# A change to a kernel

A Trainium2 kernel in Tile for eight cores. Each change is traced through the code before it is run; then its result is given, and at the end why.

## The inputs

From the reference program:

~~~python
D_MODEL = 2048
BATCH = 1
SEQ = 256
DEPTH = 1
CHUNK = 64
H_A = 8
DK_A = 128
DV_A = 128
D_A = H_A * DK_A
H_B = 8
DH_B = 128
D_B = H_B * DH_B
N_PAST_CHUNKS = 8
BAND = N_PAST_CHUNKS + 1
REL_FUTURE = CHUNK - 1
REL_PAST = 2 * CHUNK - 1
N_REL = REL_FUTURE + REL_PAST + 1
D_FF = -(-8 * D_MODEL // (3 * 256)) * 256
N_IN = 4 * D_A + 3 * D_B + 2 * D_MODEL
EPS = 1e-6
kernel_name = "hybrid_hgrn2_chunkattn_gated_block"
_drawn_inputs = setup_float32
def setup_float32(seed: int = 0) -> dict:
    key = jax.random.key(0)
    ks = jax.random.split(key, 16)
    f32 = jnp.float32
    def nrm(k, shape, scale):
        return jax.random.normal(k, shape, f32) * scale
    return {
        "x": nrm(ks[0], (BATCH, SEQ, D_MODEL), 1.0),
        "w_in": nrm(ks[1], (DEPTH, D_MODEL, N_IN), D_MODEL ** -0.5),
        "b_gate": nrm(ks[2], (DEPTH, 2 * D_MODEL), 0.02),
        "norm_mix": 1.0 + nrm(ks[3], (DEPTH, D_MODEL), 0.02),
        "norm_ffn": 1.0 + nrm(ks[4], (DEPTH, D_MODEL), 0.02),
        "hgrn_lb_logits": nrm(ks[5], (DEPTH + 1, D_A), 0.5),
        "hgrn_out_gain": 1.0 + nrm(ks[6], (DEPTH, D_A), 0.02),
        "q_gain": 1.0 + nrm(ks[7], (DEPTH, DH_B), 0.02),
        "k_gain": 1.0 + nrm(ks[8], (DEPTH, DH_B), 0.02),
        "rel_bias": nrm(ks[9], (DEPTH, H_B, N_REL), 0.1),
        "w_proj_a": nrm(ks[10], (DEPTH, D_A, D_MODEL), D_A ** -0.5),
        "w_proj_b": nrm(ks[11], (DEPTH, D_B, D_MODEL), D_B ** -0.5),
        "w_out": nrm(ks[12], (DEPTH, D_MODEL, D_MODEL), D_MODEL ** -0.5),
        "w_ffn_in": nrm(ks[13], (DEPTH, D_MODEL, 2 * D_FF), D_MODEL ** -0.5),
        "w_ffn_out": nrm(ks[14], (DEPTH, D_FF, D_MODEL), D_FF ** -0.5),
    }
def setup_float32(seed=0):
    import zlib
    import numpy as np
    out = dict(_drawn_inputs(seed))
    spreads = {}
    factors = {'b_gate': 8.0,
     'norm_mix': 5.508,
     'norm_ffn': 16.623,
     'hgrn_lb_logits': 2.881,
     'hgrn_out_gain': 7.943,
     'q_gain': 8.0,
     'k_gain': 8.0,
     'rel_bias': 24.472}
    for name, (base, spread) in spreads.items():
        noise = np.random.default_rng([zlib.crc32(name.encode()), seed]).standard_normal(out[name].shape)
        drawn = base * np.exp(spread * noise) if base else spread * noise
        out[name] = __import__('jax').numpy.asarray(drawn.astype(out[name].dtype))
    for name, factor in factors.items():
        out[name] = (out[name] * factor).astype(out[name].dtype)
    return out
def setup_inputs():
    return {k: jnp.asarray(v).astype(jnp.bfloat16) for k, v in setup_float32(0).items()}
~~~

## The kernel

This version passes the check below.

~~~python
import numpy as np
import ml_dtypes
from concourse import bass, mybir
ACT = mybir.ActivationFunctionType
OP = mybir.AluOpType
BF = mybir.dt.bfloat16
F32 = mybir.dt.float32
I32 = mybir.dt.int32
AX = mybir.AxisListType
GROUPS = [list(range(8))]
EIGHT = ("core_a", "core_b", "hbm")
EPS = 1e-6
D = 2048
KT = 16
FH = 704
DEPTH = 4
SYNC = mybir.DependencyInfo(mybir.DependencyClass.Sync, mybir.DependencyReason.DATA)
LEVELS = (128, 64, 32, 16, 8, 4, 2, 1)
C_ID, C_J, C_MASK, C_BLK = 0, 128, 256, 448
def input_shard_spec():
    return {
        "norm_ffn": (None, EIGHT),
        "hgrn_lb_logits": (None, EIGHT),
        "hgrn_out_gain": (None, EIGHT),
        "rel_bias": (None, EIGHT, None),
        "w_proj_a": (None, None, EIGHT),
        "w_proj_b": (None, None, EIGHT),
        "w_out": (None, None, EIGHT),
        "w_ffn_out": (None, None, EIGHT),
    }
def _constants():
    c = np.zeros((128, 576), np.float32)
    c[:, C_ID : C_ID + 128] = np.eye(128)
    c[:, C_J : C_J + 128] = np.eye(128)[::-1]
    s = (np.arange(128) % 32)[:, None]
    t = np.arange(32)[None, :]
    for j, b in enumerate((16, 8, 4, 2, 1)):
        ok = (s // (2 * b) == t // (2 * b)) & (s % (2 * b) < b) & (t % (2 * b) >= b)
        c[:, C_MASK + 32 * j : C_MASK + 32 * j + 32] = ok
    c[:, C_MASK + 160 : C_MASK + 192] = s == t
    c[:, C_BLK : C_BLK + 128] = (np.arange(128)[:, None] // 32) == (np.arange(128)[None, :] // 32)
    return c.astype(ml_dtypes.bfloat16)
def kernel(tc, ins, outs):
    nc = tc.nc
    V, S, P, T, Q = nc.vector, nc.scalar, nc.gpsimd, nc.tensor, nc.sync
    out = outs[0]
    consts = nc.inline_tensor(_constants(), name="consts_tab")
    relx = nc.dram_tensor("relx", [384], BF)
    with (
        tc.sbuf_pool(name="sb", bufs=1) as sb,
        tc.psum_pool(name="psA", bufs=4) as psA,
        tc.psum_pool(name="psB", bufs=4) as psB,
        tc.manual_schedule(engines={mybir.EngineType.PE, mybir.EngineType.SP, mybir.EngineType.DVE, mybir.EngineType.Activation, mybir.EngineType.Pool}),
    ):
        def bank(pool=psA):
            return pool.tile([128, 512], F32, name="bank", tag="bank")
        def bankb():
            return bank(psB)
        def tl(shape, dt, name, tag=None):
            return sb.tile(shape, dt, name=name, tag=tag or name)
        cst = tl([128, 576], BF, "cst")
        zid = tl([128, 384], BF, "zid")
        ones = tl([128, 1], BF, "ones")
        ident = cst[:, C_ID : C_ID + 128]
        anti = cst[:, C_J : C_J + 128]
        mask = cst[:, C_MASK : C_MASK + 192]
        blk = cst[:, C_BLK : C_BLK + 128]
        w_fq = tl([128, 2, KT, 128], BF, "w_fq", "s_fq")
        w_qk = tl([128, KT, 256], BF, "w_qk", "s_b")
        w_ig = tl([128, KT, 256], BF, "w_ig", "s_ig")
        w_v = tl([128, 1, KT, 128], BF, "w_v")
        w_g = tl([128, KT, 512], BF, "w_g", "s_g")
        w_pa = tl([128, 8, 256], BF, "w_pa")
        w_pb = tl([128, 8, 256], BF, "w_pb")
        w_o = tl([128, KT, 256], BF, "w_o")
        w_fhi = tl([128, KT, 2, 320], BF, "w_fhi")
        w_half = tl([128, KT, 2, 64], BF, "w_half", "s_half")
        w_flo = tl([128, KT, 2, 384], BF, "w_flo")
        x_own = tl([128, 2, 256], BF, "x_own")
        x_sb = tl([128, 2, D], BF, "x_sb", "s_x")
        hT = tl([128, KT, 256], BF, "hT", "s_h")
        rmix = tl([16, 128], BF, "rmix")
        rows = tl([16, 128], BF, "rows")
        gmix = tl([128, 16], F32, "gmix")
        cols = tl([128, 16], F32, "cols")
        onesf = tl([128, 256], F32, "onesf")
        mhalf = tl([128, 4], F32, "mhalf")
        V.memset(rows[:], 0.0)
        V.memset(mhalf[:], -0.5)
        V.memset(onesf[:], 1.0)
        V.memset(ones[:], 1.0)
        V.memset(zid[:], 0.0)
        def rpow(dst, src):
            P.tensor_scalar(dst, src, EPS, None, OP.add)
            P.tensor_tensor(dst, dst, mhalf[:, 0 : src.shape[-1]], OP.pow)
        snd = [tl([128, 8, 2, 128], BF, "snd_qk", "s_y"), tl([128, 8, 2, 128], BF, "snd_ig", "s_yB")]
        for t in snd:
            V.memset(t[:], 0.0)
        order = []
        def load(dst, src, after=None):
            i = Q.dma_start(out=dst, in_=src).ins
            for dep in ([order[-DEPTH].name] if len(order) >= DEPTH else []) + ([after.name] if after else []):
                tc.add_manual_dep(i, dep, SYNC, reason="load order")
            order.append(i)
            return i
        Q.dma_start(out=rmix[:], in_=ins["norm_mix"][0, :].rearrange("(k p) -> k p", p=128))
        Q.dma_start(out=cst[:, 0:128], in_=consts[:, 0:128])
        for h in range(2):
            for c in range(2):
                Q.dma_start(out=x_sb[:, h, 1024 * c : 1024 * c + 1024], in_=ins["x"][0, 128 * h : 128 * h + 128, 1024 * c : 1024 * c + 1024])
        tc.keep_in_program_order(S.preload_act_table_set("exp_and_others"))
        P.dma_start(out=rows[6:8], in_=ins["hgrn_lb_logits"][:, :])
        P.dma_start(out=rows[8:9], in_=ins["q_gain"][:, :])
        P.dma_start(out=rows[9:10], in_=ins["k_gain"][:, :])
        P.dma_start(out=rows[0:2], in_=ins["norm_ffn"][0, :].rearrange("(k p) -> k p", p=128))
        pid_q = nc.sync.partition_id()
        pid_p = nc.gpsimd.partition_id()
        slot_s = (nc.scalar.partition_id() % 4) * 2
        slot_v = (nc.vector.partition_id() % 4) * 2
        from_v = nc.vector.partition_id() // 2
        rel_row = tl([1, 384], BF, "rel_row")
        gain_bc = tl([128, 128], BF, "gain_bc")
        for j in range(2):
            P.dma_start(
                out=rows[2 + 2 * j : 4 + 2 * j],
                in_=ins["b_gate"][0, bass.ds(pid_p * 256 + D * j, 256)].rearrange("(k p) -> k p", p=128),
            )
        P.dma_start(out=rel_row[:, 64:255], in_=ins["rel_bias"][0, :, :])
        P.dma_start(out=cst[:, 128:576], in_=consts[:, 128:576])
        P.dma_start(out=gain_bc[:], in_=ins["hgrn_out_gain"][0, :].partition_broadcast(128))
        wi = ins["w_in"][0].rearrange("(k p) n -> p k n", p=128)
        def load_heads(dst, ty):
            for k in range(0, KT, 4):
                load(dst[:, k : k + 4], wi[:, k : k + 4, bass.ds(pid_q * 128 + 1024 * ty, 128)])
        def load_pair(dst, c0):
            for k in range(0, KT, 4):
                load(dst[:, k : k + 4], wi[:, k : k + 4, bass.ds(pid_q * 256 + c0, 256)])
        load_pair(w_qk, 4096)
        load_heads(w_fq[:, 0], 1)
        load_heads(w_fq[:, 1], 0)
        load_pair(w_ig, 2048)
        load_heads(w_v[:, 0], 6)
        for k in range(0, KT, 4):
            for j in range(2):
                load(
                    w_g[:, k : k + 4, 256 * j : 256 * j + 256],
                    wi[:, k : k + 4, bass.ds(pid_q * 256 + 7168 + D * j, 256)],
                )
        def load_proj():
            for w, nm in ((w_pb, "w_proj_b"), (w_pa, "w_proj_a")):
                for k in range(0, 8, 4):
                    load(w[:, k : k + 4], ins[nm][0].rearrange("(k p) n -> p k n", p=128)[:, k : k + 4])
        def load_out(after):
            for k in range(0, KT, 4):
                load(w_o[:, k : k + 4], ins["w_out"][0].rearrange("(k p) n -> p k n", p=128)[:, k : k + 4], after if k == 0 else None)
        wf = ins["w_ffn_in"][0].rearrange("(k p) n -> p k n", p=128)
        def load_ffn(hi, ks, after):
            t, c0, w = (w_fhi, 384, 320) if hi else (w_flo, 0, 384)
            n = ks.step
            for k in ks:
                for u in range(2):
                    load(t[:, k : k + n, u], wf[:, k : k + n, bass.ds(pid_q * FH + 5632 * u + c0, w)], after)
                    after = None
        load_proj()
        pc = bankb()
        T.matmul(pc[:, 0:16], rmix[:], ident[0:16, 0:16], start=True, stop=True)
        V.tensor_copy(gmix[:], pc[:, 0:16])
        ss = tl([128, 2], F32, "ss")
        rstd = tl([128, 2], F32, "rstd")
        junk = tl([128, D], BF, "junk", "s_E")
        diag = tl([128, 256], F32, "diag")
        R = tl([128, 256], F32, "R")
        hbg = tl([128, 4], F32, "hbg")
        lb = tl([128, 8], F32, "lb")
        qk = tl([128, 1], F32, "qk")
        G = tl([128, 256], BF, "G")
        c1, c2, c4, nc4 = (lb[:, i : i + 1] for i in (2, 3, 4, 5))
        def square(h):
            S.activation(junk[:], x_sb[:, h], ACT.Square, scale=D**-0.5, accum_out=ss[:, h : h + 1])
        for h in range(2):
            if h == 0:
                square(0)
            for g4 in range(4):
                pt = bank()
                for j in range(4):
                    k = 4 * g4 + j
                    T.matmul(pt[:, 128 * j : 128 * j + 128], x_sb[:, h, 128 * k : 128 * k + 128], ident, start=True, stop=True)
                if h == 1 and g4 % 2 == 1:
                    for j in range(4):
                        k = 4 * g4 + j
                        S.activation(hT[:, k, 128 * h : 128 * h + 128], pt[:, 128 * j : 128 * j + 128], ACT.Copy, scale=gmix[:, k : k + 1])
                else:
                    V.tensor_tensor(
                        hT[:, 4 * g4 : 4 * g4 + 4, 128 * h : 128 * h + 128],
                        pt[:].rearrange("p (k t) -> p k t", k=4),
                        gmix[:, 4 * g4 : 4 * g4 + 4].unsqueeze(2).to_broadcast([128, 4, 128]),
                        OP.mult,
                    )
        square(1)
        V.tensor_copy(zid[:, 128:256], ident)
        trow = tl([1, 128], BF, "trow")
        srow = tl([1, 128], BF, "srow")
        V.memset(trow[:], 0.0)
        V.memset(trow[:, 0:64], 1.0)
        V.memset(srow[:], 0.0)
        V.memset(srow[:, 64:128], -1e30)
        rpow(rstd[:], ss[:])
        P.tensor_copy(x_own[:], x_sb[:, :, bass.ds(pid_p * 256, 256)])
        def tables():
            T.matmul(pc[:, 16:32], rows[:], ident[0:16, 0:16], start=True, stop=True)
            V.tensor_copy(cols[:], pc[:, 16:32])
            V.tensor_tensor(lb[:, 0:1], cols[:, 7:8], cols[:, 6:7], OP.subtract)
            S.activation(lb[:, 0:1], lb[:, 0:1], ACT.Exp)
            V.tensor_tensor(qk[:], cols[:, 8:9], cols[:, 9:10], OP.mult)
            V.tensor_scalar(hbg[:], cols[:, 2:6], 0.5, None, OP.mult)
            V.tensor_scalar(lb[:, 0:1], lb[:, 0:1], 1.0, None, OP.add)
            V.tensor_scalar(qk[:], qk[:], 128.0**-0.5, None, OP.mult)
            V.reciprocal(lb[:, 1:2], lb[:, 0:1])
            V.tensor_copy(rel_row[:, 0:64], rel_row[:, 64:65].to_broadcast([1, 64]))
            V.tensor_copy(rel_row[:, 255:384], rel_row[:, 254:255].to_broadcast([1, 129]))
            V.tensor_scalar(lb[:, 2:3], lb[:, 1:2], 0.5, 0.5, OP.mult, OP.add)
            V.tensor_scalar(lb[:, 3:4], lb[:, 1:2], -0.5, 0.5, OP.mult, OP.add)
            V.tensor_scalar(lb[:, 4:5], lb[:, 1:2], -0.25, 0.25, OP.mult, OP.add)
            V.tensor_scalar(lb[:, 5:6], lb[:, 1:2], 0.25, -0.25, OP.mult, OP.add)
            P.dma_start(out=relx[:].rearrange("(o n) -> o n", o=1), in_=rel_row[:])
            P.dma_start(out=G[:], in_=bass.AP(relx, 0, [[1, 128], [1, 256]]))
        def scale_rows():
            pR = bankb()
            for h in range(2):
                w = slice(128 * h, 128 * h + 128)
                T.matmul(pR[:, w], onesf[:, 0:128], diag[:, w], start=True, stop=True)
            S.copy(R[:], pR[:, 0:256])
        xfq = tl([128, 2, 256], F32, "xfq")
        th = tl([128, 2, 256], F32, "th")
        lf = tl([128, 256], F32, "lf")
        b = tl([128, 256], F32, "b")
        k_ = tl([128, 256], BF, "k_")
        q_ = tl([128, 256], BF, "q_")
        d = tl([128, 8, 256], F32, "d", "s_x")
        E_ = tl([128, 8, 256], BF, "E", "s_E")
        qke = tl([128, 16, 256], BF, "qke", "s_qk")
        qe, ke = qke[:, 0:8], qke[:, 8:16]
        natB = tl([128, 2, 256], BF, "natB")
        natI = tl([128, 2, 256], BF, "natI")
        natV = tl([128, 256], BF, "natV")
        def sides(ap, B):
            v = ap.rearrange("p (n w) -> p n w", w=2 * B)
            return v[:, :, 0:B], v[:, :, B : 2 * B]
        def level_diff(ls, p1, p2):
            for l in ls:
                B = LEVELS[l]
                bl, br = sides(b[:], B)
                dl, dr = sides(d[:, l], B)
                mid = bl[:, :, B - 1 : B].to_broadcast([128, 128 // B, B])
                (P if B in p1 else V).tensor_tensor(dl, mid, bl, OP.subtract)
                (P if B in p2 else V).tensor_tensor(dr, br, mid, OP.subtract)
        def level_mult(l0, l1):
            n = l1 - l0
            V.tensor_tensor(ke[:, l0:l1], E_[:, l0:l1], k_[:].unsqueeze(1).to_broadcast([128, n, 256]), OP.mult)
            V.tensor_tensor(qe[:, l0:l1], E_[:, l0:l1], q_[:].unsqueeze(1).to_broadcast([128, n, 256]), OP.mult)
        def project(w):
            p = [bank() for _ in range(2)]
            n = w.shape[-1]
            for k in range(KT):
                for h in range(2):
                    T.matmul(p[h][:, 0:n], hT[:, k, 128 * h : 128 * h + 128], w[:, k], start=k == 0, stop=k == KT - 1)
                if k % 4 == 3 and k < KT - 1:
                    yield
            result["nat"] = p
        def hgrn_front():
            V.tensor_tensor(xfq[:, 0], pfq[0][:, 0:256], R[:], OP.mult)
            S.activation(th[:, 0], xfq[:, 0], ACT.Tanh, scale=0.5)
            S.preload_act_table_set("natural_log_exp_and_others")
            S.activation(lf[:], th[:, 0], ACT.Ln, bias=c1, scale=c2)
            S.preload_act_table_set("exp_and_others")
            V.tensor_scalar(k_[:], th[:, 0], nc4, c4, OP.mult, OP.add)
            V.tensor_tensor_scan(b[:], onesf[:], lf[:], 0.0, OP.mult, OP.add)
            level_diff(range(0, 3), (32,), (32,))
            S.activation(E_[:, 0:3], d[:, 0:3], ACT.Exp)
        def hgrn_front2():
            V.tensor_tensor(xfq[:, 1], pfq[1][:, 0:256], R[:], OP.mult)
            S.activation(th[:, 1], xfq[:, 1], ACT.Tanh, scale=0.5)
            level_diff(range(3, 8), (8, 2), (16, 4))
            V.scalar_tensor_tensor(q_[:], th[:, 1], 1.0, xfq[:, 1], OP.add, OP.mult)
        def hgrn_mid():
            S.activation(E_[:, 3:6], d[:, 3:6], ACT.Exp)
            S.activation(E_[:, 6:8], d[:, 6:8], ACT.Exp)
            for l, B in enumerate(LEVELS[:3]):
                el, er = sides(E_[:, l], B)
                V.tensor_tensor(sides(ke[:, l], B)[0], el, sides(k_[:], B)[0], OP.mult)
                V.tensor_tensor(sides(qe[:, l], B)[1], er, sides(q_[:], B)[1], OP.mult)
            level_mult(3, 6)
            level_mult(6, 8)
        anchors = {}
        result = {}
        def attention():
            s4 = tl([128, 4], F32, "s4")
            r4 = tl([128, 4], F32, "r4")
            jk = tl([128, 128], BF, "jk")
            for c in range(2):
                S.activation(jk[:], natB[:, 0, 128 * c : 128 * c + 128], ACT.Square, scale=128**-0.5, accum_out=s4[:, c : c + 1])
            kk = tl([128, 2, 128], F32, "kk")
            V.scalar_tensor_tensor(kk[:].rearrange("p h c -> p (h c)"), natB[:, 1], 1.0 / 128, natB[:, 1], OP.mult, OP.mult)
            V.reduce_sum(s4[:, 2:4], kk[:], axis=AX.X)
            rpow(r4[:], s4[:])
            yield
            qn = tl([128, 4, 128], BF, "qn")
            pt = bankb()
            for c in (2, 3, 0, 1):
                V.tensor_scalar(qn[:, c], natB[:, c // 2, 128 * (c % 2) : 128 * (c % 2) + 128], r4[:, c : c + 1], None, OP.mult)
                T.matmul(pt[:, 128 * c : 128 * c + 128], qn[:, c], ident, start=True, stop=True)
            qT = tl([128, 256], BF, "qT")
            kT = tl([128, 256], BF, "kT")
            S.copy(kT[:], pt[:, 256:512])
            S.activation(qT[:], pt[:, 0:256], ACT.Copy, scale=qk[:])
            yield
            sc = bankb()
            for h, j in ((0, 0), (1, 0), (1, 1)):
                o = sc[:, 128 * (h + j) : 128 * (h + j) + 128]
                T.matmul(o, G[:, 0:128] if j == h else G[:, 128:256], anti, start=True, stop=False)
                if j == h:
                    T.matmul(o, trow[:], srow[:], start=False, stop=False)
                T.matmul(o, qT[:, 128 * h : 128 * h + 128], kT[:, 128 * j : 128 * j + 128], start=False, stop=True)
            yield
            mx = tl([128, 4], F32, "mx")
            pr = tl([128, 384], BF, "pr")
            ws = [slice(0, 128), slice(128, 384)]
            for h in range(2):
                V.reduce_max(mx[:, h : h + 1], sc[:, ws[h]], axis=AX.X)
                V.tensor_scalar(mx[:, h : h + 1], mx[:, h : h + 1], -1.0, None, OP.mult)
                S.activation(pr[:, ws[h]], sc[:, ws[h]], ACT.Exp, bias=mx[:, h : h + 1], accum_out=mx[:, 2 + h : 3 + h])
            yield
            for h in range(2):
                V.reciprocal(mx[:, 2 + h : 3 + h], mx[:, 2 + h : 3 + h])
                V.tensor_scalar(pr[:, ws[h]], pr[:, ws[h]], mx[:, 2 + h : 3 + h], None, OP.mult)
            pp = bankb()
            for c in range(3):
                T.matmul(pp[:, 128 * c : 128 * c + 128], pr[:, 128 * c : 128 * c + 128], ident, start=True, stop=True)
            pT = tl([128, 384], BF, "pT")
            S.copy(pT[:], pp[:, 0:384])
            yield
            po = bankb()
            T.matmul(po[:, 0:128], natV[:, 0:128], pT[:, 0:128], start=True, stop=True)
            T.matmul(po[:, 128:256], natV[:, 0:128], pT[:, 128:256], start=True, stop=False)
            T.matmul(po[:, 128:256], natV[:, 128:256], pT[:, 256:384], start=False, stop=True)
            ys = tl([128, 256], BF, "ysB")
            anchors["yB"] = S.activation(ys[:], po[:, 0:256], ACT.Copy, scale=0.5).ins
            result["yB"] = ys
        sc_a = bankb()
        V.memset(sc_a[:, 0:256], 0.0)
        def hgrn_scores():
            sc = sc_a
            sd = bankb()
            T.matmul(sd[:, 384:512], ke[:, 0, 0:128], qe[:, 0, 128:256], start=True, stop=True)
            for h in range(2):
                t0 = 128 * h
                T.matmul(sc[0:64, t0 + 64 : t0 + 128], ke[:, 1, t0 : t0 + 64], qe[:, 1, t0 + 64 : t0 + 128], start=True, stop=True)
                for m in range(2):
                    s0 = t0 + 64 * m
                    T.matmul(sc[64 * m : 64 * m + 32, s0 + 32 : s0 + 64], ke[:, 2, s0 : s0 + 32], qe[:, 2, s0 + 32 : s0 + 64], start=True, stop=True)
            for h in range(2):
                for m in range(4):
                    w = slice(128 * h + 32 * m, 128 * h + 32 * m + 32)
                    for j in range(6):
                        kk = ke[:, 3 + j, w] if j < 5 else k_[:, w]
                        qq = qe[:, 3 + j, w] if j < 5 else q_[:, w]
                        c = 192 * h + 32 * j
                        T.matmul(sd[32 * m : 32 * m + 32, c : c + 32], kk, qq, start=True, stop=True)
            xT = tl([128, 128], BF, "xT")
            S.copy(xT[:], sd[:, 384:512])
            yield
            mk = tl([128, 2, 6, 32], F32, "mk")
            V.tensor_tensor(
                mk[:],
                sd[:, 0:384].rearrange("p (h j t) -> p h j t", h=2, j=6),
                mask.rearrange("p (j t) -> p j t", j=6).unsqueeze(1).to_broadcast([128, 2, 6, 32]),
                OP.mult,
            )
            red = tl([128, 2, 32], F32, "red")
            V.reduce_sum(red[:], mk[:].rearrange("p h j t -> p h t j"), axis=AX.X)
            yield
            ex = tl([128, 2, 4, 32], F32, "ex")
            for h in range(2):
                V.tensor_tensor(ex[:, h], red[:, h].unsqueeze(1).to_broadcast([128, 4, 32]), blk.rearrange("p (m t) -> p m t", m=4), OP.mult)
            sT = tl([128, 2, 128], BF, "sT")
            V.tensor_tensor(sT[:], ex[:].rearrange("p h m t -> p h (m t)"), sc[:, 0:256].rearrange("p (h t) -> p h t", h=2), OP.add)
            result["xT"], result["sT"] = xT, sT
        def hgrn_out():
            xT, sT = result["xT"], result["sT"]
            po = bankb()
            T.matmul(po[:, 0:128], sT[:, 0], natI[:, 0, 0:128], start=True, stop=True)
            T.matmul(po[:, 128:256], xT[:], natI[:, 0, 0:128], start=True, stop=False)
            T.matmul(po[:, 128:256], sT[:, 1], natI[:, 0, 128:256], start=False, stop=True)
            so = tl([128, 4], F32, "so")
            jk = tl([128, 128], BF, "jk2")
            ya = tl([128, 2, 128], BF, "ya")
            for h in range(2):
                S.activation(jk[:], po[:, 128 * h : 128 * h + 128], ACT.Square, scale=128**-0.5, accum_out=so[:, h : h + 1])
            rpow(so[:, 2:4], so[:, 0:2])
            yield
            gg = result["gg"]
            py = bankb()
            for h in range(2):
                V.scalar_tensor_tensor(ya[:, h], po[:, 128 * h : 128 * h + 128], so[:, 2 + h : 3 + h], gg[:, h], OP.mult, OP.mult)
                T.matmul(py[:, 128 * h : 128 * h + 128], ya[:, h], ident, start=True, stop=True)
            ys = tl([128, 256], BF, "ysA")
            anchors["yA"] = S.activation(ys[:], py[:, 0:256], ACT.Copy, scale=0.25).ins
            result["yA"] = ys
        def gate_a():
            gg = tl([128, 2, 128], F32, "gg")
            gv = natI[:, 1].rearrange("p (h c) -> p h c", h=2)
            S.activation(gg[:], gv, ACT.Tanh, scale=0.5)
            V.scalar_tensor_tensor(gg[:], gg[:], 1.0, gv, OP.add, OP.mult)
            V.tensor_tensor(gg[:], gg[:], gain_bc[:].unsqueeze(1).to_broadcast([128, 2, 128]), OP.mult)
            result["gg"] = gg
        def gates():
            pg = [bank() for _ in range(4)]
            for k in range(KT):
                for c in range(4):
                    T.matmul(pg[c][:, 0:256], w_g[:, k, 128 * c : 128 * c + 128], hT[:, k], start=k == 0, stop=k == KT - 1)
                if k % 2 == 1 and k < KT - 1:
                    yield
            eg = tl([128, 4, 256], F32, "eg", "s_eg")
            result["eg"] = eg
            for c in range(4):
                xg = tl([128, 256], F32, f"xg{c}", ("xfq", "th")[c % 2])
                V.tensor_tensor(xg[:], pg[c][:, 0:256], R[:], OP.mult)
                S.activation(eg[:, c], xg[:], ACT.Tanh, bias=hbg[:, c : c + 1], scale=0.5)
        def run(gen, n):
            for _ in range(n):
                next(gen, None)
        rcv = [tl([128, 8, 2, 128], BF, "rcv_qk", "s_half"), tl([128, 8, 2, 128], BF, "rcv_ig", "s_eg")]
        pqk, pig, pv = project(w_qk), project(w_ig), project(w_v[:, 0])
        att, scores = attention(), hgrn_scores()
        with tc.collective(replica_groups=GROUPS, shared_outs=[t[:] for t in rcv], sems=2) as cc0:
            sems0 = list(cc0.sems)
            def swap(i, dst):
                p = result["nat"]
                pv = [t[:, 0:256].rearrange("p (a c) -> p a c", a=2) for t in p]
                S.activation(snd[i][:, bass.ds(slot_s, 2), 0], pv[0], ACT.Copy, scale=rstd[:, 0:1])
                V.tensor_scalar(snd[i][:, bass.ds(slot_v, 2), 1], pv[1], rstd[:, 1:2], None, OP.mult)
                inc = cc0.remote_dma_broadcast_einops(rcv[i][:], snd[i][:], remote_sem=sems0[i], rearrange="R p S h f -> S p R h f")
                cc0.wait_inc(sems0[i], inc, acquire=[rcv[i][:]])
            def unpack(i, dst):
                V.tensor_copy(
                    dst[:].rearrange("p (z o) hf -> p z o hf", o=1),
                    rcv[i][:].rearrange("p (z s) h f -> p z s (h f)", z=2)[:, :, bass.ds(from_v, 1)],
                )
            def heads(i, z):
                for k in range(KT):
                    T.matmul(pfq[i][:, 0:256], w_fq[:, i, k], hT[:, k], start=k == 0, stop=k == KT - 1)
                    if z and k == 7:
                        z()
            run(pqk, 4)
            swap(0, natB)
            pfq = [bank() for _ in range(2)]
            for h in range(2):
                V.tensor_scalar(diag[:, 128 * h : 128 * h + 128], ident, rstd[:, h : h + 1], None, OP.mult)
            tables()
            heads(0, scale_rows)
            hgrn_front()
            heads(1, None)
            hgrn_front2()
            unpack(0, natB)
            run(att, 1)
            run(pig, 2)
            run(att, 1)
            run(pig, 2)
            hgrn_mid()
            swap(1, natI)
            run(att, 1)
            run(scores, 1)
            run(att, 1)
            run(scores, 1)
            run(pv, 2)
            run(scores, 1)
            run(att, 1)
            run(pv, 2)
            unpack(1, natI)
        S.activation(natV[:, 0:128], result["nat"][0][:, 0:128], ACT.Copy, scale=rstd[:, 0:1])
        V.tensor_scalar(natV[:, 128:256], result["nat"][1][:, 0:128], rstd[:, 1:2], None, OP.mult)
        yA = tl([128, 8, 256], BF, "yA", "s_y")
        yB = tl([128, 8, 256], BF, "yB", "s_yB")
        mAll = [tl([128, 8, 2, 128], BF, f"mAll{h}", ("s_E", "s_x")[h]) for h in range(2)]
        gAll = tl([128, 8, 2, 256], BF, "gAll", "s_qk")
        sAll = [tl([8, 128], F32, f"sAll{h}") for h in range(2)]
        x1b = [tl([128, 2, 128], BF, f"x1b{h}") for h in range(2)]
        def proj(h):
            w = slice(128 * h, 128 * h + 128)
            pm = bank()
            for i, (wt, y) in enumerate(((w_pa, yA), (w_pb, yB))):
                for c in range(2):
                    o = pm[:, 256 * i + 128 * c : 256 * i + 128 * c + 128]
                    for k in range(8):
                        T.matmul(o, wt[:, k, 128 * c : 128 * c + 128], y[:, k, w], start=k == 0, stop=k == 7)
            m2 = tl([128, 4, 128], F32, f"m2{h}", "m2")
            V.scalar_tensor_tensor(m2[:], result["eg"][:, :, w], 1.0, pm[:].rearrange("p (c t) -> p c t", c=4), OP.add, OP.mult)
            ms = tl([128, 2, 128], BF, f"ms{h}")
            anchors[f"m{h}"] = V.tensor_tensor(ms[:], m2[:, 0:2], m2[:, 2:4], OP.add).ins
            return ms
        w2lo = tl([128, 8, 3, 256], BF, "w2lo", "s_b")
        w2hi = tl([128, 8, 2, 256], BF, "w2hi", "s_fq")
        w2h = tl([128, 4, 256], BF, "w2h", "s_ig")
        shared = [t[:] for t in (yA, yB, *mAll, *sAll)] + [gAll[:, :, :, 0:128], gAll[:, :, :, 128:256]]
        with tc.collective(replica_groups=GROUPS, shared_outs=shared, sems=8) as cc:
            sems = list(cc.sems)
            def gather(dst, src, pat="R p f -> S p R f"):
                sem = sems.pop(0)
                inc = cc.remote_dma_broadcast_einops(dst, src, remote_sem=sem, repeat=pat)
                cc.wait_inc(sem, inc, acquire=[dst])
            PAT3 = "R p c f -> S p R c f"
            ga, out_a = gates(), hgrn_out()
            run(att, 1)
            run(out_a, 1)
            gather(yB[:], result["yB"][:])
            gate_a()
            run(ga, 2)
            run(out_a, 1)
            gather(yA[:], result["yA"][:])
            load_out(None)
            load_ffn(True, range(0, KT, 2), None)
            load_ffn(False, range(0, KT, 4), None)
            run(ga, 6)
            for h in range(2):
                ms = proj(h)
                gather(mAll[h][:], ms[:], PAT3)
            def wout(h):
                px = bank()
                for e in range(2):
                    o = px[:, 128 * e : 128 * e + 128]
                    T.matmul(o, x_own[:, h, 128 * e : 128 * e + 128], ident, start=True, stop=False)
                    for k in range(KT):
                        T.matmul(o, w_o[:, k, 128 * e : 128 * e + 128], mAll[h][:, k // 2, k % 2], start=False, stop=k == KT - 1)
                pv = px[:, 0:256].rearrange("p (c t) -> p c t", c=2)
                gx = tl([128, 2, 128], BF, f"gx{h}")
                V.tensor_scalar(gx[:, 0], pv[:, 0], cols[:, 0:1], None, OP.mult)
                anchors[f"g{h}"] = V.tensor_scalar(gx[:, 1], pv[:, 1], cols[:, 1:2], None, OP.mult).ins
                gather(gAll[:, :, :, 128 * h : 128 * h + 128], gx[:], PAT3)
                sq = tl([128, 2, 128], BF, f"sq{h}", "sq")
                S.activation(sq[:], pv, ACT.Square)
                pq = bankb()
                for e in range(2):
                    T.matmul(pq[0:1, 0:128], ones[:, 0:1], sq[:, e], start=e == 0, stop=e == 1)
                sr = tl([1, 128], F32, f"sr{h}")
                S.copy(sr[:], pq[0:1, 0:128])
                gather(sAll[h][:], sr[:], "R p f -> S (R p) f")
                V.tensor_copy(x1b[h][:], pv)
                return sq
            for h in range(2):
                wout(h)
            w2d = ins["w_ffn_out"][0].rearrange("(r f) n -> r f n", r=8)
            for f in range(2):
                for q in range(0, 8, 4):
                    load(w2hi[:, q : q + 4, f], w2d[q : q + 4, 384 + 128 * f : 512 + 128 * f].rearrange("r p n -> p r n"))
            for q in range(2):
                load(w2h[64 * q : 64 * q + 64], w2d.rearrange("(a z) f n -> z f a n", z=2)[q, 640:704])
            for f in range(3):
                for q in range(0, 8, 4):
                    load(w2lo[:, q : q + 4, f], w2d[q : q + 4, 128 * f : 128 + 128 * f].rearrange("r p n -> p r n"))
        aHi = tl([128, 8, 2, 256], BF, "aHi", "s_h")
        aLo = tl([128, 8, 3, 256], BF, "aLo", "s_g")
        aH = tl([128, 8, 256], BF, "aH", "s_y")
        fAll = [tl([128, 8, n], BF, f"fAll{i}", t) for i, (n, t) in enumerate(((256, "s_x"), (128, "s_yB"), (128, "s_E")))]
        shared2 = [aH[0:64], aHi[:], aLo[:, :, 0:2], aLo[:, :, 2], *[t[:] for t in fAll]]
        with tc.collective(replica_groups=GROUPS, shared_outs=shared2, sems=7) as cc:
            sems = list(cc.sems)
            rb = tl([128, 256], F32, "rb")
            s2 = tl([128, 4], F32, "s2")
            diag2 = tl([128, 256], F32, "diag2", "diag")
            def scale_a():
                pq = bankb()
                for h in range(2):
                    T.matmul(pq[:, h : h + 1], sAll[h][:], onesf[0:8, 0:1], start=True, stop=True)
                V.tensor_scalar(s2[:, 0:2], pq[:, 0:2], 1.0 / D, None, OP.mult)
                rpow(s2[:, 2:4], s2[:, 0:2])
                for h in range(2):
                    V.tensor_scalar(diag2[:, 128 * h : 128 * h + 128], ident, s2[:, 2 + h : 3 + h], None, OP.mult)
            def scale_b():
                pb = bankb()
                T.matmul(pb[:, 0:256], onesf[:, 0:128], diag2[:], start=True, stop=True)
                S.copy(rb[:], pb[:, 0:256])
            def ffn_hi():
                pg = [[bank(), bank()], [bank(), bank()], [bankb(), None]]
                for k in range(0, KT, 2):
                    S.copy(w_half[:, k : k + 2], w_fhi[:, k : k + 2, :, 256:320])
                for k in range(KT):
                    if k == 6:
                        scale_a()
                    if k == 13:
                        scale_b()
                    for j in range(3):
                        for u in range(2):
                            if j < 2:
                                w = w_fhi[:, k, u, 128 * j : 128 * j + 128]
                            elif u == 0:
                                w = w_half[:, k].rearrange("p u c -> p (u c)")
                            else:
                                continue
                            T.matmul(pg[j][u][:, 0:256], w, gAll[:, k // 2, k % 2], start=k == 0, stop=k == KT - 1)
                return pg
            def ffn_lo(j):
                pgu = [bankb(), bankb()] if j % 2 == 0 else [bank(), bank()]
                for u in range(2):
                    for k in range(KT):
                        T.matmul(pgu[u][:, 0:256], w_flo[:, k, u, 128 * j : 128 * j + 128], gAll[:, k // 2, k % 2], start=k == 0, stop=k == KT - 1)
                return pgu
            def glu(dst, gv, uv, n):
                z = tl([128, 256], F32, "z")
                V.tensor_tensor(z[0:n], gv, rb[0:n], OP.mult)
                ez = tl([128, 256], F32, "ez")
                S.activation(ez[0:n], z[0:n], ACT.Tanh, scale=0.5)
                zu = tl([128, 256], F32, "zu")
                V.scalar_tensor_tensor(zu[0:n], uv, 0.5, rb[0:n], OP.mult, OP.mult)
                V.tensor_tensor(zu[0:n], zu[0:n], z[0:n], OP.mult)
                V.scalar_tensor_tensor(dst, ez[0:n], 1.0, zu[0:n], OP.add, OP.mult)
            pg = ffn_hi()
            tH = pg[2][0]
            u5 = tl([64, 256], F32, "u5")
            S.copy(u5[:], tH[64:128, 0:256])
            actH = tl([64, 256], BF, "actH")
            glu(actH[:], tH[0:64, 0:256], u5[:], 64)
            gather(aH[0:64], actH[:])
            actHi = tl([128, 2, 256], BF, "actHi")
            actLo = tl([128, 3, 256], BF, "actLo")
            lo = [ffn_lo(0)]
            for j in range(2):
                glu(actHi[:, j], pg[j][0][:, 0:256], pg[j][1][:, 0:256], 128)
            gather(aHi[:], actHi[:], PAT3)
            for j in range(3):
                if j < 2:
                    lo.append(ffn_lo(j + 1))
                glu(actLo[:, j], lo[j][0][:, 0:256], lo[j][1][:, 0:256], 128)
                if j == 0:
                    V.tensor_copy(aH[64:128, 0:8:2], aH[0:64, 1:8:2])
                if j == 1:
                    gather(aLo[:, :, 0:2], actLo[:, 0:2], PAT3)
            gather(aLo[:, :, 2], actLo[:, 2])
            done = 0
            for h, c0, n in ((0, 0, 256), (1, 0, 128), (1, 128, 128)):
                po = bank()
                cs = slice(c0, c0 + n)
                ts = slice(128 * h, 128 * h + 128)
                for a in range(4):
                    T.matmul(po[:, 0:n], aH[:, 2 * a, ts], w2h[:, a, cs], start=a == 0, stop=False)
                for i in range(2):
                    for r in range(8):
                        T.matmul(po[:, 0:n], aHi[:, r, i, ts], w2hi[:, r, i, cs], start=False, stop=False)
                for j in range(3):
                    for r in range(8):
                        T.matmul(po[:, 0:n], aLo[:, r, j, ts], w2lo[:, r, j, cs], start=False, stop=False)
                for e in range(2):
                    z0 = 128 - 128 * e + c0
                    T.matmul(po[:, 0:n], x1b[h][:, e], zid[:, z0 : z0 + n], start=False, stop=e == 1)
                f = tl([128, n], BF, f"f{done}")
                S.copy(f[:], po[:, 0:n])
                gather(fAll[done][:], f[:])
                Q.dma_start(out=out[0, ts, :].rearrange("p (r c) -> p r c", r=8)[:, :, cs], in_=fAll[done][:])
                done += 1
~~~

## The check

Each version is built for the chip and then run in the instruction-level simulator with its race detector on. The run must end, and the outputs must be finite and agree with the reference within bounds. A version can fail by a data race, a semaphore race, a deadlock, NaN or inf, wrong values, a read of memory that it has not written, or a refusal by the build. The simulator fills memory that was never written with NaN and refuses most reads of bytes that still belong to an earlier tile. Tile gives a tile its slot at its first write; tiles of one tag take their slots in the order in which the code first writes them, while other ready work may be reordered; a deadlock over slots is found when the kernel is built.

## Change 1, to the kernel above

~~~diff
--- before.py
+++ after.py
@@ -204,8 +204,14 @@
         V.memset(trow[:, 0:64], 1.0)
         V.memset(srow[:], 0.0)
         V.memset(srow[:, 64:128], -1e30)
+        V.tensor_copy(rel_row[:, 0:64], rel_row[:, 64:65].to_broadcast([1, 64]))
+        V.tensor_copy(rel_row[:, 255:384], rel_row[:, 254:255].to_broadcast([1, 129]))
         rpow(rstd[:], ss[:])
+        for h in range(2):
+            V.tensor_scalar(diag[:, 128 * h : 128 * h + 128], ident, rstd[:, h : h + 1], None, OP.mult)
+        P.dma_start(out=relx[:].rearrange("(o n) -> o n", o=1), in_=rel_row[:])
         P.tensor_copy(x_own[:], x_sb[:, :, bass.ds(pid_p * 256, 256)])
+        P.dma_start(out=G[:], in_=bass.AP(relx, 0, [[1, 128], [1, 256]]))
         def tables():
             T.matmul(pc[:, 16:32], rows[:], ident[0:16, 0:16], start=True, stop=True)
             V.tensor_copy(cols[:], pc[:, 16:32])
@@ -216,14 +222,10 @@
             V.tensor_scalar(lb[:, 0:1], lb[:, 0:1], 1.0, None, OP.add)
             V.tensor_scalar(qk[:], qk[:], 128.0**-0.5, None, OP.mult)
             V.reciprocal(lb[:, 1:2], lb[:, 0:1])
-            V.tensor_copy(rel_row[:, 0:64], rel_row[:, 64:65].to_broadcast([1, 64]))
-            V.tensor_copy(rel_row[:, 255:384], rel_row[:, 254:255].to_broadcast([1, 129]))
             V.tensor_scalar(lb[:, 2:3], lb[:, 1:2], 0.5, 0.5, OP.mult, OP.add)
             V.tensor_scalar(lb[:, 3:4], lb[:, 1:2], -0.5, 0.5, OP.mult, OP.add)
             V.tensor_scalar(lb[:, 4:5], lb[:, 1:2], -0.25, 0.25, OP.mult, OP.add)
             V.tensor_scalar(lb[:, 5:6], lb[:, 1:2], 0.25, -0.25, OP.mult, OP.add)
-            P.dma_start(out=relx[:].rearrange("(o n) -> o n", o=1), in_=rel_row[:])
-            P.dma_start(out=G[:], in_=bass.AP(relx, 0, [[1, 128], [1, 256]]))
         def scale_rows():
             pR = bankb()
             for h in range(2):
@@ -272,19 +274,20 @@
             S.activation(th[:, 0], xfq[:, 0], ACT.Tanh, scale=0.5)
             S.preload_act_table_set("natural_log_exp_and_others")
             S.activation(lf[:], th[:, 0], ACT.Ln, bias=c1, scale=c2)
-            S.preload_act_table_set("exp_and_others")
             V.tensor_scalar(k_[:], th[:, 0], nc4, c4, OP.mult, OP.add)
+        def hgrn_scan():
             V.tensor_tensor_scan(b[:], onesf[:], lf[:], 0.0, OP.mult, OP.add)
             level_diff(range(0, 3), (32,), (32,))
+            S.preload_act_table_set("exp_and_others")
             S.activation(E_[:, 0:3], d[:, 0:3], ACT.Exp)
-        def hgrn_front2():
             V.tensor_tensor(xfq[:, 1], pfq[1][:, 0:256], R[:], OP.mult)
             S.activation(th[:, 1], xfq[:, 1], ACT.Tanh, scale=0.5)
-            level_diff(range(3, 8), (8, 2), (16, 4))
-            V.scalar_tensor_tensor(q_[:], th[:, 1], 1.0, xfq[:, 1], OP.add, OP.mult)
-        def hgrn_mid():
+        def hgrn_front2():
+            level_diff(range(3, 8), (16, 4), (8, 2))
             S.activation(E_[:, 3:6], d[:, 3:6], ACT.Exp)
             S.activation(E_[:, 6:8], d[:, 6:8], ACT.Exp)
+        def hgrn_mid():
+            V.scalar_tensor_tensor(q_[:], th[:, 1], 1.0, xfq[:, 1], OP.add, OP.mult)
             for l, B in enumerate(LEVELS[:3]):
                 el, er = sides(E_[:, l], B)
                 V.tensor_tensor(sides(ke[:, l], B)[0], el, sides(k_[:], B)[0], OP.mult)
@@ -426,6 +429,10 @@
                 xg = tl([128, 256], F32, f"xg{c}", ("xfq", "th")[c % 2])
                 V.tensor_tensor(xg[:], pg[c][:, 0:256], R[:], OP.mult)
                 S.activation(eg[:, c], xg[:], ACT.Tanh, bias=hbg[:, c : c + 1], scale=0.5)
+        def warm(n):
+            p = bank()
+            for _ in range(n):
+                T.matmul(p[:, 0:384], ident, zid[:], start=True, stop=True)
         def run(gen, n):
             for _ in range(n):
                 next(gen, None)
@@ -449,36 +456,35 @@
             def heads(i, z):
                 for k in range(KT):
                     T.matmul(pfq[i][:, 0:256], w_fq[:, i, k], hT[:, k], start=k == 0, stop=k == KT - 1)
-                    if z and k == 7:
+                    if z and k == 3:
                         z()
             run(pqk, 4)
             swap(0, natB)
             pfq = [bank() for _ in range(2)]
-            for h in range(2):
-                V.tensor_scalar(diag[:, 128 * h : 128 * h + 128], ident, rstd[:, h : h + 1], None, OP.mult)
             tables()
             heads(0, scale_rows)
             hgrn_front()
-            heads(1, None)
-            hgrn_front2()
             unpack(0, natB)
             run(att, 1)
-            run(pig, 2)
+            hgrn_scan()
+            heads(1, None)
+            run(pig, 3)
             run(att, 1)
-            run(pig, 2)
-            hgrn_mid()
+            hgrn_front2()
+            run(pig, 1)
             swap(1, natI)
             run(att, 1)
+            hgrn_mid()
+            run(pv, 4)
             run(scores, 1)
             run(att, 1)
-            run(scores, 1)
-            run(pv, 2)
-            run(scores, 1)
-            run(att, 1)
-            run(pv, 2)
-            unpack(1, natI)
+            run(scores, 2)
         S.activation(natV[:, 0:128], result["nat"][0][:, 0:128], ACT.Copy, scale=rstd[:, 0:1])
         V.tensor_scalar(natV[:, 128:256], result["nat"][1][:, 0:128], rstd[:, 1:2], None, OP.mult)
+        V.tensor_copy(
+            natI[:].rearrange("p (z o) hf -> p z o hf", o=1),
+            rcv[1][:].rearrange("p (z s) h f -> p z s (h f)", z=2)[:, :, bass.ds(from_v, 1)],
+        )
         yA = tl([128, 8, 256], BF, "yA", "s_y")
         yB = tl([128, 8, 256], BF, "yB", "s_yB")
         mAll = [tl([128, 8, 2, 128], BF, f"mAll{h}", ("s_E", "s_x")[h]) for h in range(2)]
@@ -488,7 +494,7 @@
         def proj(h):
             w = slice(128 * h, 128 * h + 128)
             pm = bank()
-            for i, (wt, y) in enumerate(((w_pa, yA), (w_pb, yB))):
+            for i, wt, y in ((1, w_pb, yB), (0, w_pa, yA)):
                 for c in range(2):
                     o = pm[:, 256 * i + 128 * c : 256 * i + 128 * c + 128]
                     for k in range(8):
@@ -510,17 +516,20 @@
                 cc.wait_inc(sem, inc, acquire=[dst])
             PAT3 = "R p c f -> S p R c f"
             ga, out_a = gates(), hgrn_out()
+            run(ga, 1)
             run(att, 1)
             run(out_a, 1)
+            gate_a()
+            run(ga, 1)
+            run(att, 1)
             gather(yB[:], result["yB"][:])
-            gate_a()
-            run(ga, 2)
+            run(ga, 1)
             run(out_a, 1)
             gather(yA[:], result["yA"][:])
             load_out(None)
             load_ffn(True, range(0, KT, 2), None)
             load_ffn(False, range(0, KT, 4), None)
-            run(ga, 6)
+            run(ga, 8)
             for h in range(2):
                 ms = proj(h)
                 gather(mAll[h][:], ms[:], PAT3)
@@ -546,8 +555,10 @@
                 gather(sAll[h][:], sr[:], "R p f -> S (R p) f")
                 V.tensor_copy(x1b[h][:], pv)
                 return sq
+            warm(10)
             for h in range(2):
                 wout(h)
+            warm(16)
             w2d = ins["w_ffn_out"][0].rearrange("(r f) n -> r f n", r=8)
             for f in range(2):
                 for q in range(0, 8, 4):
~~~

### Trace

**Step 1. Hunks in order.**
- Hunk 1: the two `rel_row` padding copies, the two `diag` writes, and the `relx` and `G` DMAs move up next to `rpow(rstd[:], ss[:])`.
- Hunk 2: those `rel_row` copies and DMAs leave `tables()`.
- Hunk 3: `hgrn_front` is cut after `k_`. A new `hgrn_scan` holds `b`, `d[:, 0:3]`, `E_[:, 0:3]`, `xfq[:, 1]` and `th[:, 1]`. `hgrn_front2` holds levels 3 to 7 and their Exp; `q_` moves to `hgrn_mid`.
- Hunk 4: `warm(n)` is added: one psA bank, `n` matmuls of 384 columns.
- Hunk 5: `scale_rows` fires at k == 3; the calls in the first collective are reordered; the `natI` unpack moves after it.
- Hunk 6: `proj` does `w_pb` before `w_pa`.
- Hunk 7: the `att`, `out_a` and `ga` runs are reordered.
- Hunk 8: `warm(10)` and `warm(16)` go around the `wout` loop.

**Step 2. Hunk 1: do the moved reads have writers?** `rel_row[:, 64:255]` is written by the earlier `P.dma_start(out=rel_row[:, 64:255], ...)`. The copies fill 0:64 and 255:384, so all 384 elements exist before the `relx` DMA. `G` reads index p + c, at most 127 + 255 = 382, inside 384. `diag` reads `rstd`, written by `rpow` on Pool just above, and `ident`, loaded at the start. The write of `relx` stands before its read in the code. Nothing is out of order here.

**Step 3. Hunk 3 with hunk 5: who writes `pfq[1]` before it is read?** The new body of `hgrn_scan` ends:
`V.tensor_tensor(xfq[:, 1], pfq[1][:, 0:256], R[:], OP.mult)`
`S.activation(th[:, 1], xfq[:, 1], ACT.Tanh, scale=0.5)`
The `def hgrn_front2():` line that used to stand above these two was removed and reinserted below them, so they belong to `hgrn_scan`.

The new call order is `heads(0, scale_rows)`, `hgrn_front()`, `unpack(0, natB)`, `run(att, 1)`, `hgrn_scan()`, `heads(1, None)`. The only writer of `pfq[1]` is `T.matmul(pfq[i][:, 0:256], w_fq[:, i, k], ...)` with i = 1, inside `heads(1, None)`. `heads(0, ...)` writes `pfq[0]` only, for k = 0 to 15. So the read of `pfq[1]` is traced before its first write at k = 0.

**Step 4. Could the dependency tracking turn this into a read after the matmuls?** Dependencies follow the order of the code: the read comes first, so it can only make the later matmul wait for it. All five engines are in `tc.manual_schedule`, and the call order places the Vector read ahead of the sixteen matmuls. There is no later second read of `pfq[1]`; `hgrn_front2` now starts at `level_diff(range(3, 8), ...)`. The fault holds.

**Step 5. What would lie in those bytes?** psA has 4 slots. The transpose loop takes 8 `pt` banks, indices 0 to 7; `pqk` takes the next two, and `pfq` the two after. If slots rotate, `pfq[1]` falls in slot 3, last held by `pt` number 7. A slot is given at first write, so at the read `pfq[1]` has none of its own data: the bytes are an earlier tile's or unwritten. The exact message is not determined by the printed lines.

**Step 6. Other parts of hunk 5.** `scale_rows` at k == 3 writes a psB bank in the middle of the `pfq[0]` group in psA. Its start flag clears written-bits of a whole bank, as the Trainium skill's PSUM page states, but that is another bank, so `pfq[0]` keeps its sum. `project` yields at k = 3, 7 and 11 and finishes on the fourth call: `run(pig, 3)` plus `run(pig, 1)` sets `result["nat"]` before `swap(1, natI)`. `run(pv, 4)` replaces it after the swap has read it. `scores` gets 1 + 2 = 3 calls, enough to set `xT` and `sT`. `q_` is written at the head of `hgrn_mid`, before its first reader.

**Step 7. The `natI` unpack after the collective.** `cc0.wait_inc(sems0[i], inc, acquire=[rcv[i][:]])` was issued in `swap(1, natI)`. `rcv[1]` shares tag `s_eg` with `eg`, whose first write comes at the eighth `ga` call; the unpack is traced before that. The bytes are still those of `rcv_ig`.

**Step 8. Hunk 7 counts.** `att` needs six calls: four in the first collective, then two, the second before `gather(yB[:], result["yB"][:])`. `gate_a()` precedes the second `out_a` call, which reads `result["gg"]`. `ga` gets 1 + 1 + 1 + 8 = 11 calls against 8 needed; `next(gen, None)` absorbs the excess.

**Step 9. Hunks 4, 6 and 8.** `zid` is zeroed and its middle copied early; 384 fp32 columns fit one bank of 512. `warm`'s bank is never read. In `proj`, the four column groups are each finished before the next begins, so the swapped order changes no sum.

**Step 10. Forecast.** One fault stands: `hgrn_scan()` reads `pfq[1]` before `heads(1, None)` writes it. It is met on every schedule, early in the run, before wrong values could reach an output. A refusal at build, or a stall over a tile with no slot, is less likely than a report of reading unwritten or foreign bytes. The expected failure is a read of memory not written by its own tile.

Verdict before the run: it reads memory that it has not written, or goes out of bounds (chance of passing: 3 in 100).

### Result

The version read memory that it had not written, or went out of bounds.

~~~text
concourse.bass_interp.WorkerFailure: Worker process crashed during simulation: 1 (exit code 1), 2 (exit code 1), 3 (exit code 1), 4 (exit code 1), 5 (exit code 1), 6 (exit code 1), 7 (exit code 1)
Worker 1 raised RuntimeError: Attempt to read data for psum tensor bank_339 (id: 14) accessed memory that's potentially conflicting with
- bank_255 (line 56, id: 9)
(The other workers' errors are in this exception's `raised`, and on stderr.)
~~~

## Trying a fix

Step 3 found this. The refused PSUM tile bank_339 (id 14) is likely `pfq[1]`, read without its own write; bank_255 (id 9, line 56) is likely the earlier psA bank whose bytes it meets. `heads(1, None)` must be traced before `hgrn_scan()`.

~~~diff
--- before.py
+++ after.py
@@ -467,6 +467,6 @@
             unpack(0, natB)
             run(att, 1)
+            heads(1, None)
             hgrn_scan()
-            heads(1, None)
             run(pig, 3)
             run(att, 1)
~~~

The sixteen matmuls now precede the read of `pfq[1]`. `hgrn_scan` has no Tensor instruction, so every engine keeps its own queue order and only the dependency turns round. `pqk` and `pfq` fill four psA slots; `pig` and `pv` wait for earlier readers, with no cycle found. The remaining risks are the `natI` unpack outside its collective and the `Square` under the logarithm table set. Both look sound. Chance of passing: 86 in 100.

The patched version passed the check.

The patched version passed, which confirms the missing order on `pfq[1]`; the tile names stay likely, and it was not run on a chip. The patch cures the fault and gives up no part of the change. The next `att` step's Vector work still queues behind the read, which waits for sixteen matmuls. Putting the two lines at the head of `hgrn_front2` would be another place to mend. No hunk was tested alone.

## Why change 1 failed

A read takes its data from writes that stand before it in code order; Tile draws no dependency on a later write. The check adds that a tile gets its slot at its first write, and that most reads of bytes that still belong to an earlier tile are refused.

In the kernel that passed at first, the two lines that write `xfq[:, 1]` and `th[:, 1]` stood in `hgrn_front2()`, called after `heads(1, None)`, and that order protected them.

By the code a chip would be harmed too (not run): the read takes leftover PSUM values into `xfq[:, 1]`, from there into `th[:, 1]` and `q_`.

The trace in hindsight. Step 3 decided it, and step 4 rightly ruled out a rescue by dependency tracking; the code and the patched version bear both out. Recounted: `pqk` and `pfq` take psA tiles 8 to 11 after eight `pt` tiles, `attention` needs six calls, `gates` eight of eleven given, `hgrn_scores` three, `project` four. Step 5 left open whether the bytes were unwritten or another tile's; the message settles it as another tile's, and that slot 3 was last held by `pt` number 7 stays unconfirmed. Step 10 ranked a build refusal or a stall lower; the run ended in the simulator's refusal.

To carry over. When calls and function boundaries are reordered in a Tile kernel, list for each read that changed place against its writers the writes whose data it needs, and check that they stand earlier in the code; a moved `def` line can shift reads into another function without altering them.
